# A change to a kernel

A Trainium2 kernel in raw Bass. Each change is traced through the code before it is run; then its result is given, and at the end why.

## The inputs

From the reference program:

~~~python
D_MODEL = 1024
BATCH = 1
SEQ = 512
DEPTH = 2
DEC_BATCH = 8
DEC_SEQ = 1
PAST_LEN = 4096
PAGE_SIZE = 128
N_EVEN = (DEPTH + 1) // 2
N_ODD = DEPTH // 2
D_A = D_MODEL // 2
D_B = D_MODEL // 2
N_HEADS = 8
HEAD_DIM = D_A // N_HEADS
N_KV_HEADS = 2
Q_PER_KV = N_HEADS // N_KV_HEADS
IDX_HEADS = 8
IDX_DIM = 64
TOPK_MAX = 256
Q_BLOCK = 128
N_BUCKETS = 32
REL_MAX_EXACT = N_BUCKETS // 2
REL_MAX_DIST = 128
RG_BLOCKS = 8
RG_BLOCK = D_B // RG_BLOCKS
RG_CONV = 4
RG_C = 8.0
D_C = D_MODEL
CHUNK = 128
C_GROUPS = 8
C_GROUP_DIM = D_C // C_GROUPS
D_FF = 256 * ((8 * D_MODEL // 3 + 255) // 256)
FFN_CONV = 3
EPS = 1e-6
AB_SPLITS = (N_HEADS * HEAD_DIM, N_KV_HEADS * HEAD_DIM, N_KV_HEADS * HEAD_DIM,
             IDX_HEADS * IDX_DIM, IDX_DIM, IDX_HEADS, D_B, D_B)
P_AB = sum(AB_SPLITS)
kernel_name = 'hybrid_dsa_rglru_gmlp_step'
~~~

The reference program's inputs, by name, type and shape:

~~~text
x_prompt: float32 [1, 512, 1024]
x_sample: float32 [8, 1, 1024]
cache_k: float32 [1, 320, 128, 2, 64]
cache_v: float32 [1, 320, 128, 2, 64]
cache_idx_k: float32 [1, 320, 128, 64]
state_rglru_h: float32 [1, 8, 512]
state_rglru_conv: float32 [1, 8, 3, 512]
state_ffn_conv: float32 [2, 8, 2, 2816]
page_table: int32 [8, 32]
norm_mix: float32 [2, 1024]
norm_ffn: float32 [2, 1024]
norm_final: float32 [1024]
rel_bias: float32 [32, 8]
w_in_ab: float32 [1, 1024, 2376]
w_out_ab: float32 [1, 1024, 1024]
rg_conv_w: float32 [1, 4, 512]
rg_conv_b: float32 [1, 512]
rg_wa: float32 [1, 8, 64, 64]
rg_ba: float32 [1, 512]
rg_wx: float32 [1, 8, 64, 64]
rg_bx: float32 [1, 512]
rg_lambda: float32 [1, 512]
w_in_c: float32 [1, 1024, 2048]
b_in_c: float32 [1, 2048]
sgu_norm: float32 [1, 1024]
sgu_w: float32 [1, 8, 128, 128]
sgu_b: float32 [1, 8, 128]
w_out_c: float32 [1, 1024, 1024]
ffn_w_up: float32 [2, 1024, 5632]
ffn_conv_w: float32 [2, 3, 2816]
ffn_conv_b: float32 [2, 2816]
ffn_w_down: float32 [2, 2816, 1024]
~~~

## The kernel

This version passes the check below. Parts that the changes do not touch are left out, as marked.

~~~python
import math
from contextlib import ExitStack
import numpy as np
import concourse.bass as bass
from concourse import mybir
ACT = mybir.ActivationFunctionType
ALU = mybir.AluOpType
AX = mybir.AxisListType
F32 = mybir.dt.float32
F32R = mybir.dt.float32r
BF16 = mybir.dt.bfloat16
I32 = mybir.dt.int32
P = 128
D = 1024
KT_D = D // P
SEQ, DEC = 512, 8
T = SEQ + DEC
# ... lines 18 to 20 left out
NF = D_FF // P
# ... lines 22 to 31 left out
TOPK_P, TOPK_S = 128, 256
PAGES, PAGE, NEG_SLOT = 32, 128, 32
RUN = 32
NT = RUN + 1
BIG = 1e30
# ... lines 37 to 41 left out
    at, out = 0, {}
# ... lines 43 to 51 left out
        self.eng, self.sem, self.base, self.n = eng, sem, 0, 0
    def link(self, ins):
        ins.then_inc(self.sem, 1)
        self.n += 1
        self.eng.wait_ge(self.sem, self.base + self.n)
# ... lines 57 to 63 left out
def build_step(nc, ins, outs):
# ... lines 65 to 67 left out
    with ExitStack() as ctx:
        sem = lambda name: ctx.enter_context(nc.semaphore(name))
        base = 16512
        limit = nc.sbuf_usable_end
        def at(name, shape, dt, offset):
            size = int(np.prod(shape[1:])) * (2 if dt == BF16 else 4)
            assert offset % 32 == 0 and offset + size <= limit, (name, offset, size, limit)
            return nc.alloc_sbuf_tensor_at(name, shape, dt, offset=offset)
        o_res = base
        o_xn = o_res + KT_D * T * 4
        o_raw = o_xn + 2 * KT_D * T * 4
        o_whl = o_raw + 2 * SLAB * 4
        o_h = o_whl + 4 * SLAB * 4
        o_tmp = o_h + 2 * NF * T * 4
        o_const = o_tmp + 16640
# ... lines 83 to 85 left out
        w_raw = [at(f"w_raw{i}", [P, 8, 256], F32, o_raw + i * SLAB * 4) for i in range(2)]
# ... lines 87 to 90 left out
        sq = at("sq", [P, 2, T], F32, o_tmp)
        acc = at("acc", [P, 2, T], F32, o_tmp + 4160)
        rstd = at("rstd", [P, T], F32, o_tmp + 8320)
        xn = [at(f"xn{i}", [P, T], F32, o_tmp + 10400 + 2080 * i) for i in range(3)]
        gbuf = [at(f"gbuf{i}", [P, GW], F32, o_tmp + 2176 * i) for i in range(2)]
        t1 = at("t1", [P, GW - 2], F32, o_tmp + 4352)
        t2 = at("t2", [P, GW - 2], F32, o_tmp + 6528)
        gel = at("gel", [P, GW - 2], F32, o_tmp + 8704)
        hf = [at(f"hf{i}", [P, T], F32, o_tmp + 10880 + 2080 * i) for i in range(2)]
        ident = at("ident", [P, P], F32, o_const)
        ones = at("ones", [P, P], F32, o_const + 512)
# ... lines 102 to 112 left out
        sw = at("sw", [P, NT, 8], F32, o + 6144); o += 8192
# ... lines 114 to 125 left out
        o_ik = o
        ik = [at(f"ik{i}", [P, RUN * 64], F32, o + 8192 * i) for i in range(2)]; o += 16384
        sc = at("sc", [P, DEC, NT], F32, o); o += 1056
        sbias = at("sbias", [P, NT, 8], F32, o); o += 1056
# ... lines 130 to 133 left out
        assert o <= o_tmp, (o, o_tmp)
        sdist = at("sdist", [32, NT * P], F32, o_q)
        dist = at("dist", [32, 640], F32, o_gg)
        fneg = at("fneg", [8, 640], F32, o_gg + 2560)
        flip = at("flip", [P, P], F32, o_gg + 5120)
        relt = at("relt", [32, 8], F32, o_gg + 5632)
        tabf = at("tabf", [P, 8, SEQ], F32, o_ik)
        rr, ii, th = (at(n, [P, 4, T], F32, o_xn + 8320 * i) for i, n in enumerate(("rr", "ii", "th")))
        xc = at("xc", [P, 4, T], F32, o_tmp + 8192)
        q1 = at("q1", [P, 4, T], F32, o_xr)
        wax = at("wax", [P, 2, 4, P], F32, o_qi)
# ... lines 145 to 151 stand in the diff
        before = at("before", [P, P], F32, o); o += 512
        eq = at("eq", [P, DEC, NT], F32, o); o += 1056
        smin = at("smin", [P, 1], F32, o); o += 32
        assert o <= o_qi + 16512
        gt = at("gt", [P, DEC, NT], F32, o_qi + 8448)
        pre = at("pre", [P, DEC, NT], F32, o_qi + 9504)
        cmpb = at("cmpb", [P, DEC, NT], BF16, o_wi)
        onesb = at("onesb", [P, P], BF16, o_wi + 544)
        mrow = at("mrow", [P, DEC * 8], F32, o_wi + 800)
        mdiag = at("mdiag", [64, 64], F32, o_wi + 1056)
        cnt = at("cnt", [P, DEC], F32, o_wi + 1312)
# ... lines 163 to 165 left out
        ntie = at("ntie", [P, DEC], F32, o_wi + 1440)
# ... lines 167 to 172 left out
        pt = at("pt", [P, DEC], I32, o_st + 1408)
        rows = at("rows", [P, DEC], I32, o_st + 1440)
        h0s = at("h0s", [P, 4, DEC], F32, o_st + 1472)
        cst = at("cst", [P, 4, 27], F32, o_st + 1632)
        hst = at("hst", [P, 4, 1 + DEC], F32, o_st + 2080)
        epsc = at("epsc", [P, 1], F32, o_st + 1408 + 1600 + 128)
        o = o_xn
        bm = [at(f"bm{i}", [P, SEQ], F32, o + 2048 * i) for i in range(2)]; o += 4096
        lg = [at(f"lg{i}", [P, SEQ], F32, o + 2048 * i) for i in range(2)]; o += 4096
        pr = [at(f"pr{i}", [P, SEQ], F32, o + 2048 * i) for i in range(2)]; o += 4096
# ... lines 183 to 188 stand in the diff
        ut = at("ut", [P, KT_D, T], F32, o); o += 16640
        vnat = at("vnat", [P, KT_D, SEQ], F32, o); o += 16384
        wm = at("wm", [P, KT_D, P], F32, o); o += 4096
        sb_b = at("sb_b", [P, KT_D, P], F32, o); o += 4096
        sw0 = at("sw0", [P, 8], F32, o); o += 32
        sb0 = at("sb0", [P, 8], F32, o); o += 32
        zz = [at(f"zz{i}", [P, T], F32, o + 2080 * i) for i in range(2)]; o += 4160
        yt = at("yt", [P, KT_D, T], F32, o_h)
        ps = ctx.enter_context(nc.psum_tensor("ps", [P, 8, 512], F32))
        scratch = nc.dram_tensor("bias_by_distance", (8, 640), F32)
# ... lines 199 to 201 left out
        xn_done, x_hi, x_lo = sem("xn_done"), sem("x_hi"), sem("x_lo")
# ... lines 203 to 209 left out
        d_wax, d_rgs, d_pt, d_bef = sem("d_wax"), sem("d_rgs"), sem("d_pt"), sem("d_before")
# ... lines 211 to 218 left out
            sem("topk_done"))
        gelu_b = sem("gelu_b")
        rows_done, prep, wib_rhs, wib_mm = sem("rows_done"), sem("sample_prep"), sem("wib_rhs"), sem("wib_mm")
        s_ik = [sem(f"ik_landed{i}") for i in range(2)]
        s_k = [sem(f"k_landed{i}") for i in range(2)]
        s_v = [sem(f"v_landed{i}") for i in range(2)]
        tr_done, ev_a, ev_d = sem("tr_done"), sem("ev_a"), sem("ev_d")
        sc_mm, sc_free, sc_all = sem("sc_mm"), sem("sc_free"), sem("sc_all")
        q_ready, sl_mm, sl_done = sem("q_ready"), sem("sl_mm"), sem("sl_done")
        half_done, sc_unit, sl_unit = sem("half_done"), sem("sc_unit"), sem("sl_unit")
# ... lines 229 to 236 stand in the diff
                                                         sem("e_done"), sem("sqrt_done"))
        ix_done, u_done, hs_done, rg_done, cst_done = (sem("ix_done"), sem("u_done"), sem("hs_done"),
                                                       sem("rg_done"), sem("cst_done"))
        vn_tr, vn_ev = sem("vn_tr"), sem("vn_ev")
        bm_done, qk_done, lg_done, p_done, pt_mm, pt_ev, ao_done, at_tr, at_ev = (
            sem("bm_done"), sem("qk_done"), sem("lg_done"), sem("p_done"), sem("pt_mm"), sem("pt_ev"),
            sem("ao_done"), sem("at_tr"), sem("at_ev"))
        ats_done = sem("ats_done")
        vtr, vev, mix_mm, z_done, wm_done = sem("vtr"), sem("vev"), sem("mix_mm"), sem("z_done"), sem("wm_done")
        vnorm = sem("vnorm")
# ... lines 247 to 251 left out
        halves = lambda a: a.rearrange("p (h c) -> p h c", h=2)
        def grp(parity, tile):
            return ps[:, 4 * parity + 2 * tile:4 * parity + 2 * tile + 2, 0:HT]
        def head_of(m):
            return m // 2 + 4 * (m % 2)
        FILL = {"in_ab": 0, "out_ab": 1, "up0": 2, "in_c": 3, "out_c": 4, "up1": 5}
        NORM = {"in_ab": 0, "up0": 1, "in_c": 2, "v": 3, "up1": 4, "final": 5}
        NUNITS_I, NUNITS_K = 4 * DEC, 8 * DEC
        def sample_piece(g, step):
            n = 16 * (g - 5) + step - 2
# ... lines 262 to 267 stand in the diff
            sp.dma_start(vecs[:], vec).then_inc(d_vec, 16)
            sp.dma_start(st[:], ffn0[0]).then_inc(d_st, 16)
            def load(s, slot, n=8):
                sp.dma_start(w_raw[slot][:, 0:n, :],
                             wstream[s, :, 0:n * 256].rearrange("p (k c) -> p k c", c=256)).then_inc(landed[slot], 16)
            for s in range(10):
                if s >= 2:
                    sp.wait_ge(w_hi, s - 1)
                    sp.wait_ge(w_lo, s - 1)
                load(s, s % 2)
            sp.wait_ge(act_free, 4)
            sp.wait_ge(dve_free, 4)
            sp.dma_start(k_o, kt[:]).then_inc(d_out, 16)
            sp.dma_start(v_o, vt[:]).then_inc(d_out, 16)
            sp.dma_start(ki_o, kid[0:64, :]).then_inc(d_out, 16)
# ... lines 283 to 289 stand in the diff
                with sp.Fori(0, n // 2) as i:
                    for r in range(2):
                        s = first + r + i * 2
                        sp.wait_ge(w_hi, s - 1)
                        sp.wait_ge(w_lo, s - 1)
                        src = wstream[bass.ds(s, 1), :, :].rearrange("a p (k c) -> p (a k) c", c=256)
                        sp.dma_start(w_raw[r][:], src).then_inc(landed[r], 16)
            def load_down(first):
                with sp.Fori(0, 2) as i:
                    for r in range(6):
                        s = first + r + i * 6
                        sp.wait_ge(w_hi, s - 1)
                        sp.wait_ge(w_lo, s - 1)
                        n = 6 if r % 3 == 2 else 8
                        src = wstream[bass.ds(s, 1), :, 0:n * 256].rearrange("a p (k c) -> p (a k) c", c=256)
                        sp.dma_start(w_raw[r % 2][:, 0:n, :], src).then_inc(landed[r % 2], 16)
            load_loop(12, S0["down0"] - 12)
            load_down(S0["down0"])
            sp.wait_ge(gbuf_free, NF + 2)
            sp.dma_start(f_o[0], ost[:]).then_inc(d_f0, 16)
            sp.wait_ge(h_lo, NF)
            sp.dma_start(st[:], ffn0[1]).then_inc(d_st, 16)
            load_loop(S0["in_c"], 8 + 4 + NF)
            load_down(S0["down1"])
            sp.wait_ge(gbuf_free, 2 * (NF + 2))
            sp.dma_start(f_o[1], ost[:]).then_inc(d_f0, 16)
            for k in range(KT_D):
                sp.wait_ge(y_done, k + 1)
                sp.dma_start(y_o[:, k, :], yt[:, k, :]).then_inc(d_out, 16)
            sp.wait_ge(d_f0, 32)
            sp.wait_ge(d_out, 16 * (5 + 1 + KT_D))
        @block.scalar
        def _(act):
            ch = Chain(act, astep)
            for dst, src, s in ((ident, c_ident, d_c), (relt, rel, d_tab), (dist, c_dist, d_tab),
# ... lines 325 to 327 left out
            def split(s, slot, n=8):
                act.wait_ge(landed[slot], 16 * (s // 2 + 1) if isinstance(s, int) else s)
                act.activation(w_h[slot][:, 0:n, :], w_raw[slot][:, 0:n, :], ACT.Copy).then_inc(w_hi, 1)
            def squares(n, g, done):
                return act.activation((acc if g == 0 else sq)[:], res[:, 2 * g:2 * g + 2, :], ACT.Square).then_inc(done, 1)
            def norm_root(n):
                act.wait_ge(stat_mm, n + 1)
                act.wait_ge(setup_v, 2)
                return act.activation(halves(rstd[:]), stat_ps(n), ACT.Sqrt, scale=1.0 / D,
                                      bias=epsc[:]).then_inc(rms_done, 1)
            def fill_high(fill, k, source, ready, value):
                act.wait_ge(ready, value)
                act.activation(xh[:, k, :], source, ACT.Copy).then_inc(x_hi, 1)
# ... lines 341 to 345 left out
            split(0, 0)
# ... lines 347 to 349 left out
            def evac_ab(g):
                act.wait_ge(half_done, g + 1)
                a = grp(0, 0)
                if g == 0:
                    act.activation(halves(kid[:]), a, ACT.Copy).then_inc(act_free, 1)
                elif g in (1, 2):
                    act.activation(halves(qit[:, 2 * g - 2, :]), a, ACT.Copy).then_inc(act_free, 1)
                elif g == 3:
                    act.activation(halves(vt[:]), a, ACT.Copy).then_inc(act_free, 1)
                elif g in (4, 5):
                    act.activation(halves(qt[:, 2 * g - 8, :]), a, ACT.Copy, scale=-0.125).then_inc(act_free, 1)
                elif g in (6, 7):
                    j = 2 * g - 12
                    act.activation(xr[:, j, 3:3 + HT], a[:, 0, :], ACT.Copy)
                    act.activation(xr[:, j, 3 + HT:3 + SEQ], a[:, 1, 0:SEQ - HT], ACT.Copy)
                    act.activation(xr[:, j, 3 + SEQ:].rearrange("p (b c) -> p b c", c=4)[:, :, 3],
                                   a[:, 1, SEQ - HT:HT], ACT.Copy).then_inc(act_free, 1)
# ... lines 367 to 371 left out
            def bias_tables():
                act.wait_ge(f_mm, 1)
                ch.link(act.activation(fneg[:, 0:512], ps[0:8, 4, :], ACT.Copy, scale=-1.0))
                ch.link(act.activation(fneg[:, 512:640], ps[0:8, 5, 0:128], ACT.Copy, scale=-1.0))
                act.dma_start(scratch.ap(), fneg[:]).then_inc(d_scr, 16)
                act.wait_ge(sb_mm, 1)
                act.activation(sbias[:].rearrange("p t h -> p (t h)"), ps[:, 6, 0:NT * 8], ACT.Copy,
                               scale=-1.0).then_inc(sb_ev, 1)
                act.wait_ge(d_scr, 16)
                act.dma_start(tabf[:], bass.AP(scratch.ap().tensor, 0, [[1, P], [640, 8], [1, SEQ]])).then_inc(d_scr, 16)
            def table(m):
                act.wait_ge(tab_mm, m + 1)
                act.activation(tab[:, m, :], ps[:, 4 + m % 2, :], ACT.Copy).then_inc(tab_ev, 1)
# ... lines 385 to 390 left out
            def evac_unit(u):
# ... lines 392 to 401 left out
                act.activation(dst[:].rearrange("p t c -> p (t c)"), src, ACT.Copy).then_inc(ev_a, 1)
            for g in range(10):
                if g < 9:
                    if g >= 1:
                        act.wait_ge(slab_done, g)
                    split(g + 1, (g + 1) % 2)
                if g == 0:
                    bias_tables()
                if g == 5:
# ... lines 411 to 415 left out
                    act.dma_start(before[:], c_before).then_inc(d_bef, 16)
                    act.wait_ge(sp_z, 1)
                    act.activation(lamt[:, 1, :], lamt[:, 0, :], ACT.Exp, scale=-1.0).then_inc(sp_e, 1)
# ... lines 419 to 441 left out
            act.wait_ge(sig_done, 8)
            for j in range(4):
                act.activation(th[:, j, :], rr[:, j, :], ACT.Tanh, scale=lamt[:, 6, j:j + 1]).then_inc(th_done, 1)
            for v in range(4, 8):
                evac_unit(NUNITS_I + v)
            for j in range(4):
                act.activation(rr[:, j, :], rr[:, j, :], ACT.Exp, scale=lamt[:, 7, j:j + 1]).then_inc(ex_done, 1)
            for v in range(8, 16):
                evac_unit(NUNITS_I + v)
            act.wait_ge(e_done, 4)
# ... lines 452 to 459 stand in the diff
                if i >= 2:
                    act.wait_ge(pt_mm, i - 1)
# ... lines 462 to 477 stand in the diff
            act.wait_ge(at_ev, 4)
            for k in range(4):
                fill_high(1, 4 + k, atr[:, k, :], ats_done, 2)
            def out_stage(name, norm, split_from):
                for g in range(4):
                    s = S0[name] + g
                    if s + 1 >= split_from:
                        act.wait_ge(slab_done, s)
                        split(s + 1, (s + 1) % 2)
# ... lines 487 to 494 left out
            def up_stage(layer):
                name = f"up{layer}"
                with act.Fori(0, NF // 2) as i:
                    for r in range(2):
# ... lines 499 to 503 left out
                        act.activation(w_h[(r + 1) % 2][:], w_raw[(r + 1) % 2][:], ACT.Copy).then_inc(w_hi, 1)
# ... lines 505 to 507 left out
                        act.activation(gbuf[r][:, 2:2 + HT], a[:, 0, :], ACT.Copy)
                        act.activation(gbuf[r][:, 2 + HT:2 + SEQ], a[:, 1, 0:SEQ - HT], ACT.Copy)
                        act.activation(gbuf[r][:, 2 + SEQ:].rearrange("p (b c) -> p b c", c=3)[:, :, 2],
                                       a[:, 1, SEQ - HT:HT], ACT.Copy).then_inc(act_free, 1)
# ... lines 512 to 514 left out
                        act.activation(hh[:, bass.ds(i * 2 + r, 1), :].rearrange("p a t -> p (a t)"), hf[r][:],
                                       ACT.Copy).then_inc(h_hi, 1)
            def down_stage(layer, norm):
                name = f"down{layer}"
                for q in range(12):
                    s = S0[name] + q
                    if s + 1 < NSLABS:
                        act.wait_ge(slab_done, s)
                        split(s + 1, (s + 1) % 2, 6 if (q + 1) % 3 == 2 and q < 11 else 8)
# ... lines 524 to 540 left out
            for g in range(8):
                s = S0["in_c"] + g
                act.wait_ge(slab_done, s)
                split(s + 1, (s + 1) % 2)
# ... lines 545 to 559 left out
            for k in range(KT_D):
                act.wait_ge(vtr, k + 1)
                act.activation(vnat[:, k, :], ps[:, k % 4, :], ACT.Copy).then_inc(vev, 1)
# ... lines 563 to 574 left out
        def _(pe):
# ... lines 576 to 595 left out
            def stats(n, *waits):
                for s_, v_ in waits:
                    pe.wait_ge(s_, v_)
                for h in range(2):
                    for t in range(2):
                        ins = pe.matmul(stat_ps(n)[:, h, :], ones[:], acc[:, t, h * HT:(h + 1) * HT],
# ... lines 602 to 605 left out
            def bias_products():
# ... lines 607 to 611 left out
                for t in range(NT):
# ... lines 613 to 620 left out
            def turn_weights():
                pe.wait_ge(tab_ev, 8)
                for n in range(NCH):
                    ins = pe.transpose(ps[:, 7, 8 * n:8 * n + 8], wit[0:8, n * P:(n + 1) * P], ident[0:8, 0:8])
# ... lines 625 to 637 left out
            def sample_weights():
                pe.wait_ge(relu_done, 24)
                pe.wait_ge(wib_rhs, 1)
                pe.matmul(ps[:, 7, 0:64], ones[0:8, :], mrow[0:8, :], start=True, stop=True).then_inc(wib_mm, 1)
            def unit(u):
# ... lines 643 to 656 left out
                for q in range(4):
                    ins = pe.transpose(ps[:, bank, q * P:(q + 1) * P], src[b % 2][:, (c0 + q) * P:(c0 + q + 1) * P], ident[:])
# ... lines 659 to 730 left out
            def logits_unit(v):
# ... lines 732 to 735 left out
                if v % 8 == 0 and b >= 2:
                    pe.wait_ge(sl_done, b - 1)
# ... lines 738 to 744 left out
            def count(n):
                pe.wait_ge(cmp_done, n + 1)
                pe.matmul(ps[:, 6, 0:DEC * NT], onesb[:], cmpb[:].rearrange("p b t -> p (b t)"),
                          start=True, stop=True).then_inc(cnt_mm, 1)
            for r in range(32):
                unit(NUNITS_I + 2 * r)
                unit(NUNITS_I + 2 * r + 1)
                count(r)
                if r >= 1:
                    logits_unit(2 * r - 2)
                    logits_unit(2 * r - 1)
# ... lines 756 to 768 stand in the diff
            def p_qk(i):
                blk, m = i // 8, i % 8
                rows_ = slice(64 * (m % 2), 64 * (m % 2) + 64)
                if i >= 2:
                    pe.wait_ge(lg_done, i - 1)
                pe.matmul(ps[:, i % 2, 0:P * (blk + 1)], qt[rows_, m // 2, blk * P:(blk + 1) * P],
                          kt[rows_, 0:P * (blk + 1)], start=True, stop=True).then_inc(qk_done, 1)
            def p_turn(i):
                pe.wait_ge(p_done, i + 1)
                if i >= 2:
                    pe.wait_ge(pt_ev, i - 1)
                for n in range(i // 8 + 1):
                    ins = pe.transpose(ps[:, 2 + i % 2, n * P:(n + 1) * P], pr[i % 2][:, n * P:(n + 1) * P], ident[:])
# ... lines 782 to 785 left out
                if i == 0:
                    pe.wait_ge(vn_ev, 1)
                if m == 0 and blk >= 2:
                    pe.wait_ge(at_ev, blk - 1)
                for n in range(blk + 1):
                    ins = pe.matmul(ps[:, 4 + blk % 2, 64 * m:64 * m + 64], ptt[i % 2][:, n * P:(n + 1) * P],
                                    vn[:, n, 64 * (m % 2):64 * (m % 2) + 64], start=(n == 0), stop=(n == blk))
                ins.then_inc(ap_mm, 1)
            def p_out(blk):
                pe.wait_ge(ao_done, blk + 1)
# ... lines 796 to 824 stand in the diff
                        g = G0[name] + r + i * 2
                        free(g)
                        use_slab(r, r, S0[name] + r + i * 2, True, True, xh, xl,
                                 x_wait=(x_lo, 8 * fill) if r == 0 else None)
                stats(norm, (acc_done, 3 * norm + 3))
            def up_stage(layer):
                name = f"up{layer}"
                with pe.Fori(0, NF // 2) as i:
                    for r in range(2):
                        free(G0[name] + r + i * 2)
# ... lines 835 to 861 left out
            for k in range(KT_D + 1):
                if k < KT_D:
# ... lines 864 to 866 left out
                    for n in range(NCH):
                        ins = pe.transpose(ps[:, k % 4, n * P:(n + 1) * P], vtc[:, k, n * P:(n + 1) * P], ident[:])
# ... lines 869 to 883 left out
        def _(dve):
            ch = Chain(dve, vstep)
            tt, ts, stt = dve.tensor_tensor, dve.tensor_scalar, dve.scalar_tensor_tensor
            def split(s, slot, n=8):
                dve.wait_ge(w_hi, s + 1)
                tt(w_l[slot][:, 0:n, :], w_raw[slot][:, 0:n, :], w_h[slot][:, 0:n, :].bitcast(F32),
                   ALU.subtract).then_inc(w_lo, 1)
            def add_squares(n, g, ready, value):
# ... lines 892 to 894 left out
                tt(acc[:], acc[:], sq[:], ALU.add).then_inc(acc_done, 1)
# ... lines 896 to 906 left out
            dve.memset(ones[:], 1.0).then_inc(setup_v, 1)
# ... lines 908 to 911 left out
            split(0, 0)
            norm_fill(0, 0, ("norm_mix", 0), 0)
            dve.wait_ge(d_pt, 32)
            ts(rows[:], pt[:], 4.0, col("row_mod4", 0), ALU.mult, ALU.add).then_inc(rows_done, 1)
            def evac_ab(g):
                dve.wait_ge(slab_done, g + 1)
                b = grp(0, 1)
                if g == 0:
                    ts(halves(wit[:]), b[0:8], DEC ** -0.5 * 0.125, None, ALU.mult).then_inc(dve_free, 1)
# ... lines 921 to 924 left out
                elif g in (4, 5):
                    ts(halves(qt[:, 2 * g - 7, :]), b, -0.125, None, ALU.mult).then_inc(dve_free, 1)
# ... lines 927 to 934 left out
            def topk_rounds(first, n):
                for q in range(first, first + n):
# ... lines 937 to 942 left out
                    if q % 16 == 15:
                        ts(pick[blk][:], pick[blk][:], -3.2e38, BIG, ALU.is_ge, ALU.mult).then_inc(topk_done, 1)
            def accumulate(i):
# ... lines 946 to 949 left out
                if h == 0:
                    ts(pick[blk][:], r, w, None, ALU.mult).then_inc(score_acc, 1)
                else:
                    dve.wait_ge(score_acc, i)
                    stt(pick[blk][:], r, w, pick[blk][:], ALU.mult, ALU.add).then_inc(score_acc, 1)
            def sample_operands():
# ... lines 956 to 961 left out
                tt(mrow[0:8, :].rearrange("p (b h) -> p b h", h=8),
                   ident[0:8, 0:8].rearrange("p (a h) -> p a h", a=1).broadcast_to((8, DEC, 8)),
                   wit[0:8, SEQ:T].rearrange("p (b a) -> p b a", a=1).broadcast_to((8, DEC, 8)), ALU.mult).then_inc(wib_rhs, 1)
# ... lines 965 to 971 left out
            def decay_constants():
# ... lines 973 to 976 left out
                ts(L[2], L[1], 1.0, None, ALU.add).then_inc(sp_z, 1)
                dve.wait_ge(sp_z, 2)
                dve.wait_ge(sp_l, 1)
                ch.link(ts(L[4], L[2], -1.0, 1e-30, ALU.add, ALU.max))
                ch.link(dve.reciprocal(L[4], L[4]))
                ch.link(tt(L[4], L[4], L[1], ALU.mult))
                ch.link(tt(L[4], L[4], L[3], ALU.mult))
                ch.link(stt(L[5], L[2], 1.0, L[1], ALU.is_equal, ALU.mult))
                ch.link(tt(L[4], L[4], L[5], ALU.add))
                ch.link(ts(L[5], lam, -1.0, 0.0, ALU.mult, ALU.max))
                ch.link(tt(L[4], L[4], L[5], ALU.add))
                ts(L[6], L[4], 8.0, None, ALU.mult)
                ts(L[7], L[4], -8.0, None, ALU.mult).then_inc(sp_c, 1)
            def convolution():
# ... lines 991 to 994 left out
                for j in range(4):
                    for tap in range(4):
                        w = col("rg_w", 4 * tap + j)
                        for part in range(2):
                            dst = xc[:, j, 0:SEQ] if part == 0 else xc[:, j, SEQ:T]
                            src = xr[:, j, tap:tap + SEQ] if part == 0 else quads[:, j, :, tap]
                            if tap == 0:
                                ins = ts(dst, src, w, col("rg_b", j), ALU.mult, ALU.add)
                            else:
                                ins = stt(dst, src, w, dst, ALU.mult, ALU.add)
# ... lines 1005 to 1008 left out
            def score(b):
                dve.wait_ge(sc_mm, b + 1)
                w = wib[:, b:b + 1, :].broadcast_to((P, NT, 8))
                stt(sw[:], ps[:, 6 + b % 2, 0:NT * 8].rearrange("p (t h) -> p t h", h=8), 0.0, w,
                    ALU.max, ALU.mult).then_inc(sc_free, 1)
                dve.wait_ge(sc_free, b + 1)
                return dve.tensor_reduce(sc[:, b, :], sw[:], AX.X, ALU.add)
            rounds = {4: (0, 0, 3), 5: (4, 4, 2), 6: (4, 4, 2), 7: (4, 4, 2), 8: (0, 0, 0), 9: (4, 3, 0)}
            q = 0
            for g in range(10):
                if g < 9:
                    split(g + 1, (g + 1) % 2)
# ... lines 1021 to 1055 left out
            bc = lambda a: a.rearrange("p (b a) -> p b a", a=1).broadcast_to((P, DEC, NT))
            def logits_in(b):
                dve.wait_ge(sl_mm, b + 1)
                tt(sl[:, b, :, :], ps[:, 4 + b % 2, 0:NT * 8].rearrange("p (t h) -> p t h", h=8), sbias[:],
                   ALU.add).then_inc(sl_done, 1)
            def total(n):
                dve.wait_ge(cnt_mm, n + 1)
                ch.link(dve.tensor_reduce(cnt[:], ps[:, 6, 0:DEC * NT].rearrange("p (b t) -> p b t", t=NT), AX.X, ALU.add))
            def rg_share(j):
                dve.wait_ge(th_done, j + 1)
                ch.link(ts(q1[:, j, :], th[:, j, :], 1.0, None, ALU.add))
                ch.link(dve.reciprocal(q1[:, j, :], q1[:, j, :]))
                stt(th[:, j, :], th[:, j, :], 2.0, q1[:, j, :], ALU.mult, ALU.mult).then_inc(e_done, 1)
            def rg_scan():
                dve.wait_ge(ex_done, 4)
                dve.wait_ge(u_done, 1)
                for j in range(4):
                    dve.tensor_tensor_scan(xc[:, j, 0:SEQ], rr[:, j, 0:SEQ], ii[:, j, 0:SEQ], 0.0, ALU.mult, ALU.add)\
                        .then_inc(hs_done, 1)
                dve.wait_ge(d_rgs, 16)
                ch.link(tt(xc[:, :, SEQ:T], rr[:, :, SEQ:T], h0s[:], ALU.mult))
                tt(xc[:, :, SEQ:T], xc[:, :, SEQ:T], ii[:, :, SEQ:T], ALU.add).then_inc(hs_done, 1)
            for r in range(32):
                if r > 0:
                    ch.link(tt(cand[:], thr[:], bits[:, 31 - r:32 - r].broadcast_to((P, DEC)), ALU.bitwise_xor))
                tt(cmpb[:], sc[:], bc(cand[:].bitcast(F32)), ALU.is_ge).then_inc(cmp_done, 1)
# ... lines 1082 to 1090 left out
                total(r)
                ch.link(ts(ge[:], cnt[:], TOPK_S - 0.5, None, ALU.is_ge))
                if r == 0:
                    ch.link(ts(thr[:], ge[:], -1.0, None, ALU.add))
                else:
                    ch.link(dve.copy_predicated(thr[:], ge[:], cand[:]))
            tf = bc(thr[:].bitcast(F32))
            tt(cmpb[:], sc[:], tf, ALU.is_gt).then_inc(cmp_done, 1)
            logits_in(DEC - 1)
            ch.link(tt(gt[:], sc[:], tf, ALU.is_gt))
            ch.link(tt(eq[:], sc[:], tf, ALU.is_equal))
            for b in range(DEC):
# ... lines 1103 to 1130 stand in the diff
                nk = P * (i // 8 + 1)
                dve.wait_ge(bm_done, i + 1)
                dve.wait_ge(qk_done, i + 1)
                if i >= 2:
                    dve.wait_ge(p_done, i - 1)
                dve.tensor_tensor_reduce(lg[i % 2][:, 0:nk], ps[:, i % 2, 0:nk], bm[i % 2][:, 0:nk], 1.0, 3.4e38,
                                         ALU.add, ALU.min, nmin[:, i % 2:i % 2 + 1]).then_inc(lg_done, 1)
            def p_turned(i):
                nk = P * (i // 8 + 1)
                dve.wait_ge(pt_mm, i + 1)
                if i >= 2:
                    dve.wait_ge(ap_mm, i - 1)
                dve.tensor_copy(ptt[i % 2][:, 0:nk], ps[:, 2 + i % 2, 0:nk]).then_inc(pt_ev, 1)
            def p_divide(blk):
                dve.wait_ge(ap_mm, 8 * (blk + 1))
                dve.wait_ge(p_done, 8 * (blk + 1))
                ch.link(dve.reciprocal(sumr[:, blk, :], sumr[:, blk, :]))
# ... lines 1148 to 1176 stand in the diff
                                o1[64 * h:64 * h + 64, :, 4 * h:4 * h + 4].rearrange("p b j -> p j b")).then_inc(ats_done, 1)
            def add_group(name, g):
                dve.wait_ge(slab_done, S0[name] + (g + 1) * (3 if name[:4] == "down" else 1))
                for t in range(2):
                    for h in range(2):
                        r = res[:, 2 * g + t, h * HT:(h + 1) * HT]
                        ins = tt(r, ps[:, 4 * (g % 2) + 2 * t + h, 0:HT], r, ALU.add)
                ins.then_inc(dve_free, 1)
            def out_stage(name, norm, split_from):
                for g in range(4):
                    s = S0[name] + g + 1
                    if s >= split_from:
                        split(s, s % 2)
# ... lines 1190 to 1192 left out
            def up_stage(layer):
                name = f"up{layer}"
                dve.wait_ge(d_st, 16 * (layer + 1))
                with dve.Fori(0, NF // 2) as i:
                    ch.enter(i, 4)
                    for r in range(2):
# ... lines 1199 to 1201 left out
                        split(s + 1, (r + 1) % 2)
# ... lines 1203 to 1207 left out
                        ch.link(ts(t1[:], gbuf[r][:, 0:n], w[0], bias, ALU.mult, ALU.add))
                        ch.link(stt(t2[:], gbuf[r][:, 1:n + 1], w[1], t1[:], ALU.mult, ALU.add))
                        stt(t1[:], gbuf[r][:, 2:n + 2], w[2], t2[:], ALU.mult, ALU.add).then_inc(conv_done, 1)
                        dve.wait_ge(gel_done, f + 1)
                        u = grp(r, 1)
                        tt(hf[r][:, 0:HT], u[:, 0, :], gel[:, 0:HT], ALU.mult)
                        tt(hf[r][:, HT:SEQ], u[:, 1, 0:SEQ - HT], gel[:, HT:SEQ], ALU.mult)
                        tt(hf[r][:, SEQ:T], u[:, 1, SEQ - HT:HT], gel[:, SEQ + 2:n:3], ALU.mult).then_inc(dve_free, 1)
                    ch.leave(NF // 2)
            def down_stage(layer, norm):
                name = f"down{layer}"
                for q in range(12):
                    s = S0[name] + q + 1
                    if s < NSLABS:
                        split(s, s % 2, 6 if (q + 1) % 3 == 2 and q < 11 else 8)
# ... lines 1223 to 1232 left out
            for g in range(8):
                s = S0["in_c"] + g
                split(s + 1, (s + 1) % 2)
                dve.wait_ge(slab_done, s + 1)
                dst, j = (vtc, 2 * g + 1) if g < 4 else (ut, 2 * g - 7)
                ts(halves(dst[:, j, :]), grp(g % 2, 1), col("b_in", (8 if g < 4 else 0) + j), None, ALU.add)\
# ... lines 1239 to 1249 left out
            for k in range(KT_D):
# ... lines 1251 to 1253 left out
                ts(z[:, SEQ:T], vtc[:, k, SEQ:T], sw0[:, k:k + 1], sb0[:, k:k + 1], ALU.mult, ALU.add)
                dve.wait_ge(mix_mm, k + 1)
                ch.link(tt(z[:, 0:SEQ].rearrange("p (n t) -> p n t", n=NCH),
                           ps[:, 4 + k % 4, :].rearrange("p (n t) -> p n t", n=NCH),
                           sb_b[:, k:k + 1, :].broadcast_to((P, NCH, P)), ALU.add))
                tt(z[:], z[:], ut[:, k, :], ALU.mult).then_inc(z_done, 1)
# ... lines 1260 to 1267 left out
        def _(pool):
            def fill_low(fill, k, source, ready, value):
                pool.wait_ge(x_hi, 8 * fill + k + 1)
                pool.tensor_tensor(xl[:, k, :], source, xh[:, k, :].bitcast(F32), ALU.subtract).then_inc(x_lo, 1)
# ... lines 1272 to 1281 left out
            pool.affine_select(out=pick[0][:], in_=pick[0][:], compare_op=ALU.is_ge, fill=BIG, base=0,
# ... lines 1283 to 1291 left out
            for blk in range(1, NCH):
                pool.wait_ge(score_acc, 8 * blk)
                part = pick[blk][:, blk * P:(blk + 1) * P]
                pool.affine_select(out=part, in_=part, compare_op=ALU.is_ge, fill=OUT, base=0,
# ... lines 1296 to 1316 left out
            pool.affine_select(out=sc[:, :, NT - 1], in_=sc[:, :, NT - 1], compare_op=ALU.is_ge, fill=OUT,
# ... lines 1318 to 1337 left out
            pool.wait_ge(rg_done, 4)
            pool.wait_ge(hst_done, 1)
            pool.wait_ge(sc_mm, DEC)
            for b in range(2):
                gather(vg, cache_v, b, s_v)
            pool.wait_ge(sl_mm, 8)
            pool.wait_ge(topk_done, 3)
            for i in range(32):
                blk, m = i // 8, i % 8
                if i >= 2:
# ... lines 1348 to 1355 stand in the diff
            for k in range(8):
                fill_low(1, k, gg[:, k, :] if k < 4 else atr[:, k - 4, :], None, 0)
            def up_stage(layer, fill):
                for k in range(KT_D):
                    fill_low(fill, k, xn[k % 3][:], None, 0)
                pool.wait_ge(d_st, 16 * (layer + 1))
                pool.wait_ge(d_out, 16 * 5)
                if layer == 1:
                    pool.wait_ge(d_f0, 16)
                for r in range(2):
                    pool.memset(gbuf[r][:, 0:2], 0.0).then_inc(gbuf_free, 1)
                with pool.Fori(0, NF // 2) as i:
                    for r in range(2):
# ... lines 1369 to 1381 left out
                        pool.tensor_tensor(one(hl, T), hf[r][:], one(hh, T).bitcast(F32), ALU.subtract).then_inc(h_lo, 1)
# ... lines 1383 to 1393 left out
def shape_constants():
# ... lines 1395 to 1400 left out
    ident = np.eye(P, dtype=np.float32)
    dist = hot(511 - np.arange(640))
    pos = RUN * np.arange(P)[None, :] + np.arange(NT)[:, None]
    sdist = hot((PAGES * PAGE - pos).reshape(-1))
    before = np.triu(np.ones((P, P), np.float32), 1)
    bits = np.repeat((1 << np.arange(31, dtype=np.int64)).astype(np.int32)[None], P, 0)
    mod4 = (np.arange(P) % 4).astype(np.float32)[:, None]
    return ident, np.ascontiguousarray(ident[::-1]), before, dist, sdist, bits, mod4
def kernel(**a):
# ... lines 1410 to 1421 left out
    q, k, v, qi, ki, wi, g, xr = np.split(w, np.cumsum([512, 128, 128, 512, 64, 8, 512]).tolist(), axis=1)
# ... lines 1423 to 1435 left out
    ident, flip, before, dist, sdist, bits, mod4 = shape_constants()
# ... lines 1437 to 1440 left out
    inputs = {
# ... lines 1442 to 1449 left out
        "cache_k": a["cache_k"].reshape(-1, RUN * P),
        "cache_v": a["cache_v"].reshape(-1, RUN * P),
        "cache_i": a["cache_idx_k"].reshape(-1, RUN * 64),
# ... lines 1453 to 1457 left out
        "c_ident": ident, "c_flip": flip, "c_before": before, "c_dist": dist, "c_sdist": sdist, "c_bits": bits,
    }
    nc = bacc.Bacc("TRN2", target_bir_lowering=False, num_devices=1)
    arrays, ins, outs = {}, [], []
# ... lines 1462 to 1479 left out
~~~

## The check

Each version is built for the chip and then run in the instruction-level simulator with its race detector on. The run must end, and the outputs must be finite and agree with the reference within bounds. A version can fail by a data race, a semaphore race, a deadlock, NaN or inf, wrong values, a read of memory that it has not written, or a refusal by the build. The simulator fills memory that was never written with NaN and refuses most reads of bytes that still belong to an earlier tile.

## Change 1, to the kernel above

~~~diff
--- before.py
+++ after.py
@@ -145,7 +145,7 @@
         ikt = [at(f"ikt{i}", [P, 4, P], F32, o_tmp + 2048 * i) for i in range(4)]
         kg = [at(f"kg{i}", [P, RUN * P], F32, o_whl + 16384 * i) for i in range(2)]
         kts = [at(f"kts{i}", [P, 4, P], F32, o_ik + 2048 * i) for i in range(8)]
-        vg = [at("vg0", [P, RUN * P], F32, o_tmp), at("vg1", [P, RUN * P], F32, o_raw)]
+        vg = [at("vg0", [P, RUN * P], F32, o_raw), at("vg1", [P, RUN * P], F32, o_tmp)]
         o = o_qi
         sl = at("sl", [P, DEC, NT, 8], F32, o); o += 8448
         o += 2112
@@ -183,6 +183,7 @@
         ptt = [at(f"ptt{i}", [P, SEQ], F32, o + 2048 * i) for i in range(2)]; o += 4096
         ao = [at(f"ao{i}", [P, 512], F32, o + 2048 * i) for i in range(2)]; o += 4096
         vn = at("vn", [P, NCH, P], F32, o); o += 2048
+        pvs = at("pvs", [8, DEC, P], F32, o)
         atr = at("atr", [P, 4, T], F32, o_xr)
         o = o_h
         vtc = at("vtc", [P, KT_D, T], F32, o); o += 16640
@@ -229,8 +230,9 @@
         cmp_done, cnt_mm = sem("cmp_done"), sem("cnt_mm")
         row_ready, car_mm = sem("row_ready"), sem("carry_mm")
         min_r, mint, mind, minb = sem("min_row"), sem("min_tr"), sem("min_diag"), sem("min_bcast")
-        shift_done, exp_done, sum_r, sum_mm, pv_mm, pnew_mm = (sem("shift_done"), sem("exp_done"), sem("sum_row"),
-                                                              sem("sum_mm"), sem("pv_mm"), sem("pnew_mm"))
+        shift_done, exp_done, sum_r, sum_mm, pv_mm, pv_tr = (sem("shift_done"), sem("exp_done"), sem("sum_row"),
+                                                              sem("sum_mm"), sem("pv_mm"), sem("pv_tr"))
+        pv_ev = sem("pv_ev")
         conv_rg, wax0, gate_mm, gate_free = sem("conv_rg"), sem("wax_zero"), sem("gate_mm"), sem("gate_free")
         sp_e, sp_z, sp_l, sp_c = sem("sp_e"), sem("sp_z"), sem("sp_l"), sem("sp_c")
         sig_done, th_done, ex_done, e_done, sqrt_done = (sem("sig_done"), sem("th_done"), sem("ex_done"),
@@ -262,6 +264,8 @@
             return divmod(n, 9) if 0 <= n < 9 * DEC else None
         def sample_scored(b):
             return (16 * 5 + 2 + 9 * b + 8) // 8
+        def pv_out(b):
+            return ps[0:8, 6, P:2 * P] if b % 2 == 0 else ps[0:8, 7, 0:P]
         @block.sync
         def _(sp):
             sp.dma_start(res[:], x_t).then_inc(d_x, 16)
@@ -283,7 +287,7 @@
             sp.wait_ge(hst_done, 1)
             sp.dma_start(h_o, hst[:]).then_inc(d_out, 16)
             sp.dma_start(c_o, cst[:]).then_inc(d_out, 16)
-            sp.wait_ge(pv_mm, DEC)
+            sp.wait_ge(pv_mm, DEC - 1)
             for s in (10, 11):
                 load(s, s % 2)
             def load_loop(first, n):
@@ -452,8 +456,9 @@
             act.activation(th[:], th[:], ACT.Sqrt).then_inc(sqrt_done, 1)
             for v in range(16, NUNITS_K):
                 evac_unit(NUNITS_I + v)
-            act.wait_ge(shift_done, 1)
-            act.activation(sl[:], sl[:], ACT.Exp, scale=-1.0).then_inc(exp_done, 1)
+            def evac_values(b):
+                act.wait_ge(pv_mm, b + 1)
+                act.activation(pvs[:, b, :], pv_out(b), ACT.Copy).then_inc(pv_ev, 1)
             for i in range(32):
                 nk = P * (i // 8 + 1)
                 act.wait_ge(lg_done, i + 1)
@@ -462,16 +467,23 @@
                 act.activation(pr[i % 2][:, 0:nk], lg[i % 2][:, 0:nk], ACT.Exp, scale=-1.0,
                                bias=nmin[:, i % 2:i % 2 + 1],
                                accum_out=sumr[:, i // 8, i % 8:i % 8 + 1]).then_inc(p_done, 1)
-                if i % 8 == 3 and i > 8:
+                if i == 2:
+                    act.wait_ge(shift_done, 1)
+                    act.activation(sl[:], sl[:], ACT.Exp, scale=-1.0).then_inc(exp_done, 1)
+                if i >= 9 and i % 4 == 1:
+                    evac_values((i - 9) // 4)
+                if i % 8 == 5 and i > 8:
                     n = i // 8 - 1
                     act.wait_ge(at_tr, n + 1)
                     act.activation(atr[:, :, n * P:(n + 1) * P], ps[:, 4 + n % 2, :].rearrange("p (j c) -> p j c", j=4),
                                    ACT.Copy).then_inc(at_ev, 1)
-            split(10, 0)
-            split(11, 1)
+            evac_values(6)
             act.wait_ge(at_tr, 4)
             act.activation(atr[:, :, 3 * P:4 * P], ps[:, 5, :].rearrange("p (j c) -> p j c", j=4),
                            ACT.Copy).then_inc(at_ev, 1)
+            evac_values(7)
+            split(10, 0)
+            split(11, 1)
             act.wait_ge(rg_done, 4)
             for k in range(4):
                 fill_high(1, k, gg[:, k, :], rg_done, 4)
@@ -756,13 +768,7 @@
             logits_unit(NUNITS_K - 2)
             logits_unit(NUNITS_K - 1)
             count(32)
-            pe.wait_ge(row_ready, 1)
-            pe.wait_ge(d_bef, 16)
-            pe.matmul(ps[:, 7, 0:DEC], before[:], ntie[:], start=True, stop=True).then_inc(car_mm, 1)
-            pe.wait_ge(min_r, 1)
-            pe.transpose(ps[0:64, 7, P:2 * P], mrow[:], ident[:]).then_inc(mint, 1)
-            pe.wait_ge(mind, 1)
-            pe.matmul(ps[:, 7, 2 * P:2 * P + 64], ones[0:64, :], mdiag[:], start=True, stop=True).then_inc(minb, 1)
+            pe.wait_ge(sl_done, DEC)
             for n in range(NCH):
                 ins = pe.transpose(ps[:, 5, n * P:(n + 1) * P], vt[:, n * P:(n + 1) * P], ident[:])
             ins.then_inc(vn_tr, 1)
@@ -796,29 +802,48 @@
                 for j in range(4):
                     ins = pe.transpose(ps[:, 4 + blk % 2, j * P:(j + 1) * P], ao[blk % 2][:, j * P:(j + 1) * P], ident[:])
                 ins.then_inc(at_tr, 1)
-            def s_values(b):
-                pe.wait_ge(s_v[b % 2], 16 * (b // 2 + 1))
-                for t in range(RUN):
-                    ins = pe.matmul(ps[:, 7, 8 * b:8 * b + 8], vg[b % 2][:, t * P:(t + 1) * P], sl[:, b, t, :],
+            def s_values(b, part):
+                if part == 0:
+                    pe.wait_ge(s_v[b % 2], 16 * (b // 2 + 1))
+                    if b >= 2:
+                        pe.wait_ge(pv_ev, b - 1)
+                for t in range(8 * part, 8 * part + 8):
+                    ins = pe.matmul(pv_out(b), sl[:, b, t, :], vg[b % 2][:, t * P:(t + 1) * P],
                                     start=(t == 0), stop=(t == RUN - 1))
-                ins.then_inc(pv_mm, 1)
-            for i in range(34):
+                if part == 3:
+                    ins.then_inc(pv_mm, 1)
+            for i in range(37):
                 if i < 32:
                     p_qk(i)
                 if 1 <= i < 33:
                     p_turn(i - 1)
-                if i >= 2:
+                if 2 <= i < 34:
                     p_values(i - 2)
-                if i >= 12 and i % 8 == 4:
+                if i in (12, 20, 28):
                     p_out(i // 8 - 1)
+                if i == 35:
+                    p_out(3)
+                if i == 0:
+                    pe.wait_ge(row_ready, 1)
+                    pe.wait_ge(d_bef, 16)
+                    pe.matmul(ps[:, 7, 0:DEC], before[:], ntie[:], start=True, stop=True).then_inc(car_mm, 1)
+                if i == 1:
+                    pe.wait_ge(min_r, 1)
+                    pe.transpose(ps[0:64, 7, P:2 * P], mrow[:], ident[:]).then_inc(mint, 1)
                 if i == 2:
+                    pe.wait_ge(mind, 1)
+                    pe.matmul(ps[:, 7, 2 * P:2 * P + 64], ones[0:64, :], mdiag[:], start=True, stop=True).then_inc(minb, 1)
+                if i == 4:
                     pe.wait_ge(sum_r, 1)
                     pe.matmul(ps[:, 6, 0:64], ones[:], mrow[:], start=True, stop=True)
                     pe.matmul(ps[:, 6, 64:128].rearrange("p (b h) -> p b h", h=8), ones[:], sl[:, :, RUN, :],
                               start=True, stop=True).then_inc(sum_mm, 1)
-                if i >= 3 and i % 3 == 0 and i // 3 <= DEC:
-                    s_values(i // 3 - 1)
-            p_out(3)
+                if i >= 5:
+                    s_values((i - 5) // 4, (i - 5) % 4)
+            pe.wait_ge(pv_ev, DEC)
+            for b in range(DEC):
+                ins = pe.transpose(ps[:, 7, 2 * P + 8 * b:2 * P + 8 * b + 8], pvs[:, b, :], ident[0:8, 0:8])
+            ins.then_inc(pv_tr, 1)
             def out_stage(name, fill, norm):
                 with pe.Fori(0, 2) as i:
                     for r in range(2):
@@ -1103,28 +1128,6 @@
                 ins = dve.tensor_tensor_scan(pre[:, b, :], ones[:, 0:NT], eq[:, b, :], 0.0, ALU.mult, ALU.add)
             ch.link(ins)
             dve.tensor_copy(ntie[:], pre[:, :, NT - 1]).then_inc(row_ready, 1)
-            total(32)
-            dve.wait_ge(car_mm, 1)
-            ch.link(ts(cnt[:], cnt[:], -1.0, float(TOPK_S), ALU.mult, ALU.add))
-            ch.link(tt(cnt[:], cnt[:], ps[:, 7, 0:DEC], ALU.subtract))
-            ch.link(tt(pre[:], pre[:], bc(cnt[:]), ALU.is_le))
-            ch.link(tt(pre[:], pre[:], eq[:], ALU.mult))
-            ch.link(tt(pre[:], pre[:], gt[:], ALU.add))
-            ch.link(ts(pre[:], pre[:], -1.0, -BIG, ALU.add, ALU.mult))
-            dve.wait_ge(sl_done, 8)
-            for b in range(DEC):
-                ins = tt(sl[:, b], sl[:, b], pre[:, b, :].rearrange("p (t a) -> p t a", a=1).broadcast_to((P, NT, 8)), ALU.add)
-            ch.link(ins)
-            dve.tensor_reduce(mrow[:].rearrange("p (b h) -> p b h", h=8), sl[:].rearrange("p b t h -> p b h t"),
-                              AX.X, ALU.min).then_inc(min_r, 1)
-            dve.wait_ge(mint, 1)
-            ch.link(dve.tensor_reduce(smin[0:64, :], ps[0:64, 7, P:2 * P], AX.X, ALU.min))
-            ts(mdiag[:], ident[0:64, 0:64], smin[0:64, :], None, ALU.mult).then_inc(mind, 1)
-            dve.wait_ge(minb, 1)
-            for b in range(DEC):
-                m = ps[:, 7, 2 * P + 8 * b:2 * P + 8 * b + 8].rearrange("p (a h) -> p a h", a=1).broadcast_to((P, NT, 8))
-                ins = tt(sl[:, b], sl[:, b], m, ALU.subtract)
-            ins.then_inc(shift_done, 1)
             dve.wait_ge(vn_tr, 1)
             dve.tensor_copy(vn[:].rearrange("p n c -> p (n c)"), ps[:, 5, :]).then_inc(vn_ev, 1)
             def p_logits(i):
@@ -1148,29 +1151,58 @@
                 tt(ao[blk % 2][:].rearrange("p (h d) -> p h d", d=64),
                    ps[:, 4 + blk % 2, :].rearrange("p (h d) -> p h d", d=64),
                    sumr[:, blk, :].rearrange("p (h a) -> p h a", a=1).broadcast_to((P, 8, 64)), ALU.mult).then_inc(ao_done, 1)
-            for i in range(34):
+            def s_select():
+                total(32)
+                dve.wait_ge(car_mm, 1)
+                ch.link(ts(cnt[:], cnt[:], -1.0, float(TOPK_S), ALU.mult, ALU.add))
+                ch.link(tt(cnt[:], cnt[:], ps[:, 7, 0:DEC], ALU.subtract))
+                ch.link(tt(pre[:], pre[:], bc(cnt[:]), ALU.is_le))
+                ch.link(tt(pre[:], pre[:], eq[:], ALU.mult))
+                ch.link(tt(pre[:], pre[:], gt[:], ALU.add))
+                ch.link(ts(pre[:], pre[:], -1.0, -BIG, ALU.add, ALU.mult))
+                dve.wait_ge(sl_done, 8)
+                for b in range(DEC):
+                    ins = tt(sl[:, b], sl[:, b], pre[:, b, :].rearrange("p (t a) -> p t a", a=1).broadcast_to((P, NT, 8)), ALU.add)
+                ch.link(ins)
+                dve.tensor_reduce(mrow[:].rearrange("p (b h) -> p b h", h=8), sl[:].rearrange("p b t h -> p b h t"),
+                                  AX.X, ALU.min).then_inc(min_r, 1)
+            def s_least():
+                dve.wait_ge(mint, 1)
+                ch.link(dve.tensor_reduce(smin[0:64, :], ps[0:64, 7, P:2 * P], AX.X, ALU.min))
+                ts(mdiag[:], ident[0:64, 0:64], smin[0:64, :], None, ALU.mult).then_inc(mind, 1)
+            def s_shift():
+                dve.wait_ge(minb, 1)
+                for b in range(DEC):
+                    m = ps[:, 7, 2 * P + 8 * b:2 * P + 8 * b + 8].rearrange("p (a h) -> p a h", a=1).broadcast_to((P, NT, 8))
+                    ins = tt(sl[:, b], sl[:, b], m, ALU.subtract)
+                ins.then_inc(shift_done, 1)
+            for i in range(35):
                 if i < 32:
                     p_logits(i)
                 if 1 <= i < 33:
                     p_turned(i - 1)
+                if i == 0:
+                    s_select()
                 if i == 1:
+                    s_least()
+                if i == 2:
+                    s_shift()
+                if i == 4:
                     dve.wait_ge(exp_done, 1)
                     dve.tensor_reduce(mrow[:].rearrange("p (b h) -> p b h", h=8), sl[:].rearrange("p b t h -> p b h t"),
                                       AX.X, ALU.add).then_inc(sum_r, 1)
                 if i >= 10 and i % 8 == 2:
                     p_divide(i // 8 - 1)
-                if i == 33:
-                    split(10, 0)
-                    split(11, 1)
-            p_divide(3)
+            split(10, 0)
+            split(11, 1)
             o1 = eq[:, :, 0:8].rearrange("p b h -> p b h")
             p64 = lambda a: a.rearrange("p (b h) -> p b h", h=8)
             dve.wait_ge(sum_mm, 1)
-            dve.wait_ge(pv_mm, 8)
+            dve.wait_ge(pv_tr, 1)
             ch.link(dve.reciprocal(srec[:], p64(ps[:, 6, 0:64])))
             ch.link(tt(o1, p64(ps[:, 6, 64:128]),
                        vt[:, SEQ:T].rearrange("p (b a) -> p b a", a=1).broadcast_to((P, DEC, 8)), ALU.mult))
-            ch.link(tt(o1, o1, p64(ps[:, 7, 0:64]), ALU.add))
+            ch.link(tt(o1, o1, p64(ps[:, 7, 2 * P:2 * P + 64]), ALU.add))
             ch.link(tt(o1, o1, srec[:], ALU.mult))
             for h in range(2):
                 dve.tensor_copy(atr[64 * h:64 * h + 64, :, SEQ:T],
@@ -1348,8 +1380,8 @@
                     pool.wait_ge(lg_done, i - 1)
                 pool.tensor_tensor(bm[i % 2][:, 0:P * (blk + 1)], tab[:, m, SEQ - P - P * blk:SEQ], pick[blk][:],
                                    ALU.add).then_inc(bm_done, 1)
-                if i >= 6 and i % 3 == 0 and i // 3 < DEC:
-                    b = i // 3
+                if i >= 8 and i % 4 == 0:
+                    b = i // 4
                     pool.wait_ge(pv_mm, b - 1)
                     gather(vg, cache_v, b, s_v)
             pool.wait_ge(rg_done, 4)
~~~

### Trace

1. The diff, hunk by hunk:
   - `vg` swaps homes: `vg0` to `o_raw`, `vg1` to `o_tmp`.
   - New `pvs` [8, DEC, P] F32 sits after `vn` in the `o_xn` area.
   - Semaphore `pnew_mm` goes; `pv_tr` and `pv_ev` arrive.
   - New `pv_out(b)`: bank 6 cols 128:256 for even b, bank 7 cols 0:128 for odd b.
   - SP waits `pv_mm` DEC-1 before slabs 10 and 11.
   - ACT: the Exp of `sl` moves to i == 2, `evac_values` is added, the `at_ev` trips move, and `split(10)`/`split(11)` move later.
   - PE: car/mint/minb move into the loop (37 trips); `s_values` is cut into quarters with `sl` stationary; 8 final transposes of `pvs` are added.
   - DVE: select/least/shift move into trips 0, 1, 2; `p_divide(3)` moves to i = 34; the final read takes bank 7 cols 256:320.
   - Pool: gathers run at i = 8, 12, ..., 28.

2. `vg` swap. Each buffer is 32*128*4 = 16384 B. Two raw slabs of 8*256 floats are also 16384 B, so `vg0` covers both `w_raw` slots. `vg0` serves b = 0, 2, 4, 6. SP's `sp.wait_ge(pv_mm, DEC - 1)` is 7, which comes after b = 6. Matmuls complete in program order per the Trainium skill's TensorE page, so the last read of `vg0` is over. `vg1` in `o_tmp` is read until b = 7; the next printed writers there are the ACT squares of the out stage. `out_ab` consumes x through the fills, and fills k = 4..7 need `ats_done` 2, which follows `pv_tr`. That swap is ordered.

3. Gathers. Pool at i = 8 gathers b = 2 after `pv_mm` 1 (PE trip 8); i = 28 gathers b = 7 after `pv_mm` 6 (b = 5, PE trip 28). The slot's previous reader is b-2 and the wait is b-1, so the reuse is correct.

4. Does the interleaving deadlock at the start?
   - PE trip 0: `p_qk(0)`, then `row_ready`, which DVE gives before its loop. DVE trip 0: `p_logits(0)`, then `s_select` on `car_mm`.
   - PE trip 1: `p_turn(0)` on `p_done` 1, then `min_r` from DVE trip 0. DVE trip 1 takes `mint`.
   - PE trip 2: `p_values(0)` on `vn_ev`, then `mind`. DVE trip 2 takes `minb` and gives `shift_done`.
   - ACT trip 2 posts `p_done` 3 before waiting on `shift_done`. DVE trip 4 waits for `exp_done`; PE trip 4 waits for `sum_r`.
   
   Each wait is met by an earlier or equal trip of another engine.

5. Middle and last trips.
   - ACT i = 9, 13, ..., 29 runs `evac_values(0..5)`. b = 0 ends at PE trip 8, b = 1 at trip 12, b = 5 at trip 28.
   - PE trip 13 (b = 2) waits `pv_ev` 1, given at ACT i = 9. b = 7 starts at trip 33 and needs `pv_ev` 6, given at ACT i = 29.
   - ACT i = 13 also waits `at_tr` 1 from PE trip 12, fed by `p_divide(0)` at DVE trip 10. PE trip 18 waits `at_ev` 1, from ACT i = 13. The pattern repeats at 21 and 29.
   - At the end: `p_divide(3)` at DVE trip 34, `p_out(3)` at PE trip 35, `pv_mm` 8 at trip 36. ACT takes 6, then `at_tr` 4, then 7. DVE's splits need `w_hi` 11, which ACT gives after that; `p_divide(3)` is already issued.
   
   No cycle appears.

6. PSUM. `total(32)` reads bank 6 before `min_r`; PE writes bank 6 again only at trip 4. `pv_out` alternates banks, and PE reuses a bank after `pe.wait_ge(pv_ev, b - 1)`, so ACT reads one while PE writes the other. A `start` matmul clears bits over bank 6 but leaves data, so the sums in cols 0:128 survive, and nothing accumulates onto them later. The final transposes into bank 7 follow `pv_ev` 8. DVE reads follow `pv_tr`. `vn`'s transposes into bank 5 follow `sl_done` 8, the last DVE read of banks 4 and 5.

7. Shapes. `sl[:, b, t, :]` is a [128, 8] stationary operand and the `vg` slice [128, 128] is moving, giving [8, 128] in `ps[0:8, ...]`: legal. The transpose of `pvs[:, b, :]` with `ident[0:8, 0:8]` gives [128, 8] at col 256+8b, matching DVE's `2 * P:2 * P + 64`. `mrow` is rewritten at DVE trip 4, after `exp_done`, which follows `mint`.

8. Where does `pvs` lie? From `o_xn`: bm 4096, lg 4096, pr 4096, ptt 4096, ao 4096, vn 2048 make 22528; `pvs` spans 22528..26624 on partitions 0-7. The area is `2 * KT_D * T * 4` = 33280 B. The declarations of `xh` and `xl` are left out, but the area is exactly two [P, 8, 520] F32 tensors, and row k starts at 2080*k in each. The second tensor starts at 16640: its row 2 is 20800..22880, row 3 is 22880..24960, row 4 is 24960..27040. All three overlap `pvs`.

9. Is the earlier tenant `th` (16640..24960) finished when ACT first writes `pvs`? `rg_scan` waits `u_done` on DVE, and the first `evac_values` comes after `pv_mm` 1, which depends on later DVE work. That side closes.

10. Is the next tenant held until PE has read `pvs`? The readers are PE's transposes, after `pe.wait_ge(pv_ev, DEC)`, signalled by `pv_tr`. The only printed waiter on `pv_tr` is DVE, which then gives `ats_done`. ACT, right after `evac_values(7)`, runs `split(10, 0)`, `split(11, 1)` (waiting on `landed`, whose SP loads need only `pv_mm` 7), then `fill_high(1, k, gg[:, k, :], rg_done, 4)` for k = 0..3. `rg_done` is long met. Only k = 4..7 carry `ats_done, 2`.
    
    Pool's `fill_low` waits only `x_hi` >= 8 + k + 1, with `ready` None. So the fills of rows 2 and 3 follow ACT's `pv_ev` 8 but not PE's transposes. Whichever of `xh` and `xl` is the second tensor, its rows 2 and 3 are written with no edge from the reads of `pvs`.

11. Does something order it by another path? `at_tr` 4 comes from PE trip 35, before the transposes. `pv_mm` 8 is trip 36, also before. The splits on ACT take microseconds and the eight small transposes likely finish first, but that is duration and not order. The older tenants `ao` and `vn` were covered by `at_tr` 4; `pvs` is not.

12. Weighing. Handshakes, banks, shapes and the swap hold. The fault is a write-after-read on `pvs` by fill rows 2 and 3 against the last PE transposes, unordered on every schedule for a detector that follows semaphores. Values would probably come out right on the usual timing, so the race report is the expected first failure. The left-out declarations of `xh` and `xl` are the small remaining doubt.

Verdict before the run: it fails with a data race (chance of passing: 14 in 100).

### Result

The version failed with a data race.

~~~text
RaceCondition: Single-core race (core 0)
WRITE(xl_51) without proper synchronization with prior op READ(pvs_169) which is PE instruction #2343, but this WRITE is only synchronized with PE instructions through #2342.
Prior Instruction I-4455 :  PE Matmult wait:S[pv_ev]>=8 out=[dt.float32@ps_set+3840:[[4096, 128], [1, 8]]] in=[dt.float32@ident_73_set:[[128, 8], [1, 8]], dt.float32@pvs_169_set:[[1024, 8], [1, 128]]] start_tensor_calc=True stop_tensor_calc=True is_transpose=True tile_size=(32, 128) tile_position=(0, 0) 
Current Instruction I-9208 :  PL TensorTensor wait:S[x_hi]>=11 out=[dt.float32r@xl_51_set+1040:[[4160, 128], [1, 520]]] in=[dt.float32@gg_90_set+1040:[[2080, 128], [1, 520]], dt.float32@xh_50_set+1040:[[4160, 128], [1, 520]]] op=AluOpType.subtract  update:S[x_lo]++1
  Fi
~~~

## Trying a fix

Step 10 found it: I-9208, Pool's `xl` write at +1040 (row 2, `x_hi` 11), lacks order after I-4455, PE's `pvs` read (#2343; known through #2342). One ACT wait on `pv_tr` before the fills covers both halves, through `x_hi`. The message is cut at its end.

~~~diff
--- before.py
+++ after.py
@@ -486,4 +486,5 @@
             split(11, 1)
             act.wait_ge(rg_done, 4)
+            act.wait_ge(pv_tr, 1)
             for k in range(4):
                 fill_high(1, k, gg[:, k, :], rg_done, 4)
~~~

`pv_tr` is raised by the last of the eight transposes, and each fill of either half now follows it. No cycle arises: PE needs `pv_ev` 8, which ACT gives in `evac_values(7)` before this wait, and both splits are already issued for DVE. The semaphore counts to 1 only. The remaining risk is a second race in left-out lines, around the moved buffers, that the first report hid. Chance of passing: 86 in 100.

The patched version passed the check.

The pass confirms that the missing edge was the only fault the check reports; the patched version was not run on a chip. The patch cures it. It also holds fills 0 and 1 and ACT's `xh` writes, likely clear of `pvs`, so it gives up the overlap of fills 0..3 with the eight transposes. A `pool.wait_ge(pv_tr, 1)` ahead of Pool's fill k = 2 would be the narrower place.

## Why change 1 failed

The deciding rule is the Trainium skill's: engines synchronise only through semaphores, and unsynced access to the same memory is a real hazard. Before the change `pvs` did not exist: DVE read the value sums straight from PSUM, and the tenants beside it, `ao` and `vn`, had their last PE reads behind `at_tr` 4. A chip has the same unordered pair; the splits make lost data unlikely, but this was not run.

The trace in hindsight. Step 10 decided it, on the addresses of step 8, and both hold. Step 8 rested on left-out declarations of `xh` and `xl`; the message settles that `xl` is the tensor hit at row 2. Step 9 rested on unseen readers of `th`, and the pass of the patched version reports no race there. The guess in steps 11 and 12 that values would likely survive was not run. The trace names no second fault, and the patched version showed none.

To carry over. When a change places a new scratch buffer in an area that a later stage refills, follow its last reader's completion semaphore to every engine that next writes those bytes, row by row: here `pv_tr` guarded fills 4..7 but not 2 and 3.
